# A change to a kernel

A Trainium2 kernel in Tile. Each change is traced through the code before it is run; then its result is given, and at the end why.

## The inputs

From the reference program:

~~~python
D_MODEL = 1024
BATCH = 1
SEQ = 512
DEPTH = 2
DEC_BATCH = 8
DEC_SEQ = 4
PAST_LEN = 4096
PAGE_SIZE = 128
D_PLE = 256
EPS = 1e-6
A_GROUPS = 4
D_A = D_MODEL // 2
A_CH = D_A // A_GROUPS
CHUNK = 128
D_B = D_MODEL // 2
CONV_W = 3
C_GROUPS = 4
D_C = D_MODEL // 2
C_CH = D_C // C_GROUPS
POOL_WINDOWS = (2, 4, 8, 16)
MAX_WIN = 16
N_BRANCH = 3
SPLITS = (D_A, 2 * D_A, 2 * D_A + D_B, 2 * D_A + 2 * D_B, 2 * D_A + 3 * D_B, 2 * D_A + 3 * D_B + D_C)
D_IN_TOTAL = 2 * D_A + 3 * D_B + D_C + N_BRANCH * D_MODEL
D_FF = 2816
kernel_name = 'hybrid_chunkmlp_conv_pool_decoder_step'
_drawn_inputs = setup_inputs
def setup_inputs(seed: int = 0) -> dict:
    key = jax.random.key(seed)
    ks = iter(jax.random.split(key, 48))
    def nrm(shape, scale):
        return jax.random.normal(next(ks), shape, jnp.float32) * scale
    def gain(shape):
        return 1.0 + nrm(shape, 0.05)
    L = DEPTH
    return {
        'x_prompt': nrm((BATCH, SEQ, D_MODEL), 1.0),
        'x_sample': nrm((DEC_BATCH, DEC_SEQ, D_MODEL), 1.0),
        'state_conv': nrm((L, DEC_BATCH, CONV_W - 1, D_B), 1.0),
        'state_pool': nrm((L, DEC_BATCH, MAX_WIN - 1, D_C), 1.0),
        'p_prompt': nrm((L, BATCH, SEQ, D_PLE), 1.0),
        'p_sample': nrm((L, DEC_BATCH, DEC_SEQ, D_PLE), 1.0),
        'g_ffn1': gain((L, D_MODEL)),
        'w_ffn1_up': nrm((L, D_MODEL, 2 * D_FF), D_MODEL ** -0.5),
        'w_ffn1_down': nrm((L, D_FF, D_MODEL), D_FF ** -0.5),
        'g_mix': gain((L, D_MODEL)),
        'w_in': nrm((L, D_MODEL, D_IN_TOTAL), D_MODEL ** -0.5),
        'a_ln_g': gain((L, D_A)),
        'a_ln_b': nrm((L, D_A), 0.02),
        'a_ws': nrm((L, A_GROUPS, CHUNK, CHUNK), 0.5 * CHUNK ** -0.5),
        'a_bs': 1.0 + nrm((L, A_GROUPS, CHUNK), 0.1),
        'a_out': nrm((L, D_A, D_MODEL), D_A ** -0.5),
        'b_conv': nrm((L, CONV_W, D_B), CONV_W ** -0.5),
        'b_out': nrm((L, D_B, D_MODEL), D_B ** -0.5),
        'c_w': nrm((L, C_GROUPS, C_CH, C_CH), C_CH ** -0.5),
        'c_scale': 1.0 + nrm((L, D_C), 0.1),
        'c_out': nrm((L, D_C, D_MODEL), D_C ** -0.5),
        'w_o': nrm((L, D_MODEL, D_MODEL), D_MODEL ** -0.5),
        'g_ffn2': gain((L, D_MODEL)),
        'w_ffn2_up': nrm((L, D_MODEL, 2 * D_FF), D_MODEL ** -0.5),
        'w_ffn2_down': nrm((L, D_FF, D_MODEL), D_FF ** -0.5),
        'g_ple': gain((L, D_MODEL)),
        'w_ple_gate': nrm((L, D_MODEL, D_MODEL), D_MODEL ** -0.5),
        'w_ple_proj': nrm((L, D_PLE, D_MODEL), D_PLE ** -0.5),
        'g_final': gain((D_MODEL,)),
    }
def setup_inputs(seed=0):
    import zlib
    import numpy as np
    out = dict(_drawn_inputs(seed))
    spreads = {}
    factors = {'a_ln_b': 2.895, 'g_ffn2': 2.754, 'g_ple': 20.954}
    for name, (base, spread) in spreads.items():
        noise = np.random.default_rng([zlib.crc32(name.encode()), seed]).standard_normal(out[name].shape)
        drawn = base * np.exp(spread * noise) if base else spread * noise
        out[name] = __import__('jax').numpy.asarray(drawn.astype(out[name].dtype))
    for name, factor in factors.items():
        out[name] = (out[name] * factor).astype(out[name].dtype)
    return out
~~~

## The kernel

This version passes the check below. Parts that the changes do not touch are left out, as marked.

~~~python
from collections import deque
import numpy as np
import concourse.bass as bass
import concourse.tile as tile
from concourse import mybir
F32 = mybir.dt.float32
F32R = mybir.dt.float32r
AF = mybir.ActivationFunctionType
ALU = mybir.AluOpType
PSUM = bass.MemoryType.PSUM
P = 128
L = 2
D = 1024
KD = D // P
SEQ = 512
NS = 8
TS = 4
T = SEQ + NS * TS
HT = T // 2
DFF = 2816
NFF = DFF // P
FF_PARTS = (4, 6, 6, 6)
NPLE = 2
G = 4
EPS = 1e-6
WINS = (2, 4, 8, 16)
LB = 15
CB = 2
PCOLS = LB + SEQ
QCOLS = NS * (LB + TS)
CCOLS = CB + SEQ
UC = 512
UT = UC // P
NSLOT = 85
LOADS = 9
USE_MERGE = 51
AHEAD = 4
MAX_AHEAD = 24
EXTRA = 0, 2, 0, 2, 0, 2, 2, 0
N_PLAIN = 4
RMS_AT = 7, 14
V_TICKS = 9
RMS_AT0 = 8, 1
LAST_AT = 12, 26
TOK0 = T - P
GN_FFN1, GN_MIX, GN_FFN2, GN_PLE = range(4)
PB_GF = L * 4 * KD
PB_CS = PB_GF + KD
PB_CW = PB_CS + L * G
PB_IC = PB_CW + L * 3 * G
PB_N = PB_IC + LB
SI_C = G * NS * CB
SI_N = SI_C + G * NS * LB
SO_CP = 0
SO_CS = SO_CP + G * CB
SO_CN = SO_CS + G * NS * CB
SO_PP = 0
SO_PS = SO_PP + G * LB
SO_PN = SO_PS + G * NS * LB
Z_U, Z_V, Z_B, Z_C, Z_XB, Z_XC, Z_G = 0, 4, 8, 12, 16, 20, 24
PRODUCTS = (("W21", "B11"), ("R2", "T3"), ("R3", "T2"), ("W22", "B21"), ("R1", "T1"), ("W12", "T4"), ("R4", "B22"))
N_WEIGHTS = L * (2 * (D * 2 * DFF + DFF * D) + D * 48 * P + 3 * SEQ * D + G * P * P + 2 * D * D + NPLE * P * D)
def _places(seq):
    places = []
    off = 0
    for i, (kind, spec) in enumerate(seq):
        if kind == "P" or spec[0] == 0:
            u0 = i
            at, off = off, off + P * UC * (1 if kind == "P" else 4)
        places.append((at, u0))
    assert off == N_WEIGHTS
    return places
class Null:
    def __getattr__(self, name):
        return self
    def __call__(self, *a, **k):
        return self
    def __getitem__(self, i):
        return self
NULL = Null()
class Inputs:
    def __init__(self, gain):
        self.gain = gain
        self.sets, self.tiles, self.sl, self.zs, self.fs = [], [], [], [], []
class Kern:
    def __init__(self, nc, ins, outs, sb, pp, plan=None):
        self.nc, self.ins, self.outs = nc, ins, outs
        self.sb = sb
        self.dry = plan is None
        self.seq, self.use = ([], [0]) if self.dry else plan
        self.used = 0
        self.held = ()
        self.keep = False
        self.extra = 0
# ... lines 95 to 98 left out
        self.ps = [pp.tile([P, 2, 512], F32, tag=f"ps{i}", name=f"ps{i}") for i in range(4)]
# ... lines 100 to 105 left out
        self.par = self.mk([P, PB_N], "par")
# ... lines 107 to 110 left out
        self.cso = self.mk([P, SO_CN], "cso")
# ... lines 112 to 118 left out
        self.later = []
# ... lines 120 to 124 left out
    def mk(self, shape, name, dt=F32):
        return self.sb.tile(shape, dt, tag=name, name=name)
    def slot(self, dt=F32, shape=(P, T)):
        self.used += 1
        if self.dry:
            self.use[-1] = max(self.use[-1], self.used)
            return NULL, 0
        return self.alloc(dt, shape)
    def alloc(self, dt, shape=(P, T)):
        i = self.free.popleft()
        self.names += 1
        return self.sb.tile(list(shape), dt, tag=f"s{i}", name=f"s{i}_{self.names}"), i
    def drop(self, *slots):
        self.used -= len(slots)
        if not self.dry:
            self.release(slots)
    def release(self, slots):
        self.free.extend(s[1] for s in slots)
    def bank(self, n=2):
        t = [self.ps[(self.psi + i) % 4] for i in range(n)]
        self.psi += n
        return t
    def tick(self):
        due = [f for n, f in self.later if n <= 1]
        self.later = [(n - 1, f) for n, f in self.later if n > 1]
        for f in due:
            f()
        self.bg_credit += len(self.bg) / self.bg_ticks
        self.bg_ticks = max(1, self.bg_ticks - 1)
        while self.bg and self.bg_credit > 0:
            self.bg_credit -= 1
            self.bg.popleft()()
    def background(self, fs, ticks):
        self.bg.extend(fs)
        self.bg_ticks = ticks
        self.bg_credit = 0
    def flush(self):
        while self.bg or self.later:
            while self.bg:
                self.bg.popleft()()
            self.tick()
    def weight(self, u):
        kind, spec = self.seq[u]
        return (PRODUCTS[spec[0]][0] if kind == "S" else ""), *self.places[u]
    def new_raw(self, w, u0, readers):
        t = self.alloc(F32)
        self.raw[w, u0] = [t, readers]
        return t[0][:, :UC]
    def read_raw(self, w, u0):
        return self.raw[w, u0][0][0][:, :UC]
    def done_raw(self, w, u0):
        r = self.raw[w, u0]
        r[1] -= 1
        if r[1] == 0:
            self.release((r[0],))
            del self.raw[w, u0]
    def load(self, u):
        w, at, u0 = self.weight(u)
        dma = self.nc.sync.dma_start
        def src(i=0, n=1):
            return self.ins["wts"][at:at + P * UC * n].rearrange("(p c) -> p c", c=UC * n)[:, i * UC:(i + 1) * UC]
        if w == "":
# ... lines 187 to 195 left out
    def split_add(self, u):
        w, _, u0 = self.weight(u)
        if w in ("R3", "R4"):
            a, b = ("R1", "W21") if w == "R3" else ("R3", "W22")
            self.nc.vector.tensor_add(self.new_raw(w, u0, 2 if w == "R3" else 1), self.read_raw(a, u0), self.read_raw(b, u0))
            self.done_raw(a, u0)
            self.done_raw(b, u0)
    def split_hi(self, u):
        w, _, u0 = self.weight(u)
        self.ops[u] = a, b = self.alloc(F32R), self.alloc(F32R)
        self.nc.scalar.activation(a[0][:, :UC], self.read_raw(w, u0), AF.Copy)
    def split_lo(self, u):
        w, _, u0 = self.weight(u)
        hi, lo = (t[0][:, :UC] for t in self.ops[u])
        self.nc.vector.tensor_sub(lo, self.read_raw(w, u0), hi.bitcast(F32))
        self.done_raw(w, u0)
    def stage(self, i):
        u = self.n_st[i]
        if i and self.n_st[i - 1] <= u:
            self.stage(i - 1)
        (self.load, self.split_add, self.split_hi, self.split_lo)[i](u)
        self.n_st[i] += 1
# ... lines 218 to 233 left out
        pair = self.ops.pop(self.u)
        self.held = () if self.keep else pair
        return tuple(t[0][:, :UC] for t in pair)
    def fits(self, v):
        return all(self.use[t + 1] + 2 * (v - t + 1) + LOADS + 4 <= NSLOT for t in range(self.u, min(v + 1, len(self.seq))))
    def take(self, name, l, k, m, n=1):
        if self.left == 0:
            entry = ["P", []] if self.dry else self.seq[self.u + 1]
            self.cur = self.unit(entry)
            self.tick()
            self.left = UT
        assert n <= self.left
        o = UT - self.left
        self.left -= n
        if self.dry:
            self.seq[-1][1].extend((name, l, k, m + i) for i in range(n))
        hi, lo = self.cur
        return hi[:, o * P:(o + n) * P], lo[:, o * P:(o + n) * P]
    def mm3(self, ps, w, xs, first, last):
        wh, wl = w
        xh, xl = xs
        for i, (a, b) in enumerate(((wl, xh), (wh, xh), (wh, xl))):
            for h in range(2):
                bh = b[h] if isinstance(b, tuple) else b[:, h * HT:(h + 1) * HT]
                self.nc.tensor.matmul(ps[:, h, :HT], a, bh,
                                      start=first and i == 0, stop=last and i == 2)
    def gemm(self, outs, kouter=False, hooks=()):
        pst = self.bank(len(outs))
        hooks = dict(hooks)
        n = 0
        if kouter:
            order = [(k, i) for k in range(len(outs[0][3])) for i in range(len(outs))]
        else:
            order = [(k, i) for i, o in enumerate(outs) for k in range(len(o[3]))]
        for k, i in order:
            name, l, m, xs, k0 = outs[i]
            self.mm3(pst[i], self.take(name, l, k0 + k, m), xs[k], k == 0, k == len(xs) - 1)
            n += 1
            if n in hooks:
                hooks[n]()
        return pst
    def mm_s(self, ps, w, xs, q, first, last, go_on=False):
        wh, wl = (a[:, q * P:(q + 1) * P] for a in w)
        xh, xl = xs
        for i, (a, b) in enumerate(((wl, xh), (wh, xh), (wh, xl))):
            self.nc.tensor.matmul(ps, a, b, start=first and i == 0, stop=last and i == 2, skip_group_check=go_on)
    def s_unit(self, i, name, l, m1, m2):
        assert self.left == 0
        return self.unit(("S", (i, name, l, m1, m2)))
    @staticmethod
    def pv(ps):
        return ps[:, :, :HT]
    @staticmethod
    def v2(ap):
        return ap.rearrange("p (h c) -> p h c", h=2)
    def split_to(self, src, hi, lo, scale=None):
        nc = self.nc
        if scale is None:
            nc.scalar.activation(hi, src, AF.Copy)
            nc.vector.tensor_sub(lo, src, hi.bitcast(F32))
        else:
            nc.scalar.activation(hi, src, AF.Copy, scale=scale)
            nc.vector.scalar_tensor_tensor(lo, src, scale, hi.bitcast(F32), op0=ALU.mult, op1=ALU.subtract)
    def rpair(self):
        return self.slot(F32R), self.slot(F32R)
    def split_new(self, src, scale=None):
        a, b = self.rpair()
        hi, lo = a[0][:, :], b[0][:, :]
        self.split_to(src, hi, lo, scale)
        return (hi, lo), (a, b)
    def split_later(self, t_, aps, sls, n=1):
        nc = self.nc
        a, b = self.rpair()
        hi, lo, src = a[0][:, :], b[0][:, :], t_[0][:, :]
        nc.scalar.activation(hi, src, AF.Copy)
        aps.append((hi, lo))
        sls.extend((a, b))
        def fin():
            nc.vector.tensor_sub(lo, src, hi.bitcast(F32))
            self.drop(t_)
        if n:
            self.later.append((n, fin))
        return fin
    def gain(self, l, which, m):
        o = (l * 4 + which) * KD + m
        return self.par[:, o:o + 1]
    def sumsq(self, m):
        nc = self.nc
        if m == 0:
            nc.scalar.activation(self.acc[:, :], self.x[m][:, :], AF.Square)
        else:
            s = self.slot()
            nc.scalar.activation(s[0][:, :], self.x[m][:, :], AF.Square)
            nc.vector.tensor_add(self.acc[:, :], self.acc[:, :], s[0][:, :])
            self.drop(s)
    def next_in(self, nxt, ms):
        if nxt.fs:
            for i in ms:
                if i % 2:
                    fs = nxt.fs[i // 2]
                    fs[0]()
                    fs[1]()
                    self.later += [(1 + n, f) for n, f in enumerate(fs[2:])]
        else:
            for i in ms:
                ap, sl = self.split_new(self.x[i][:, :], nxt.gain(i))
                nxt.tiles.append(ap)
                nxt.sl.extend(sl)
        for i in ms:
            self.sumsq(i)
    def s_inputs(self, gain, full):
# ... lines 345 to 347 left out
        sets, tiles, sl, zs = inp.sets, inp.tiles, inp.sl, inp.zs
        def steps(q):
            st = {}
            sets.append({})
            def load():
                st["e"] = [self.slot() for _ in range(2)]
                for i in range(2):
                    m = 2 * q + i
                    e, x = st["e"][i][0][:, :], self.x[m][:, :]
                    if full:
                        nc.vector.scalar_tensor_tensor(e, x, gain(m), self.rstd[:, :], op0=ALU.mult, op1=ALU.mult)
                    else:
                        nc.scalar.activation(e, x, AF.Copy, scale=gain(m))
            def own(hi, lo=None):
                sl.extend((hi, lo) if lo else (hi,))
                return hi[0], (lo or hi)[0]
# ... lines 364 to 383 left out
            def lo_b():
                for src, hi, lo, g in st["b"]:
                    if full:
                        nc.vector.tensor_sub(lo, src, hi.bitcast(F32))
                    else:
                        nc.vector.scalar_tensor_tensor(lo, src, g, hi.bitcast(F32), op0=ALU.mult, op1=ALU.subtract)
            def sums():
                A, E = (e[0] for e in st["e"])
                st["t"] = self.slot()
                B = st["t"][0]
                nc.vector.tensor_sub(B[:, h2], A[:, h2], E[:, h2])
                nc.vector.tensor_sub(B[:, h1], B[:, h2], A[:, h1])
                nc.vector.tensor_sub(A[:, h1], A[:, h1], A[:, h2])
                nc.vector.tensor_add(A[:, h2], E[:, h1], B[:, h1])
                self.drop(st["e"][1])
            def hi_t():
                A, B = st["e"][0][0], st["t"][0]
# ... lines 401 to 412 left out
            def lo_t():
                for src, hi, lo in st["h"]:
                    nc.vector.tensor_sub(lo, src, hi.bitcast(F32))
                self.drop(st["e"][0], st["t"])
# ... lines 417 to 419 left out
        inp.fs = [steps(q) for q in range(KD // 2)]
        return inp
    @staticmethod
    def skew(fs, lo, hi):
        n = len(fs)
        return [fs[d - i + lo][i] for d in range(n + hi - lo) for i in range(lo, hi) if 0 <= d - i + lo < n]
    def tok0(self, i):
        return i * P if i < 4 else TOK0
    def inv_sqrt(self, v, s, r, t):
        nc = self.nc
        nc.scalar.activation(s, v, AF.Sqrt)
        nc.vector.reciprocal(r, s)
        nc.vector.tensor_mul(t, r, r)
        nc.vector.tensor_mul(t, t, v)
        nc.vector.tensor_scalar(t, t, -0.5, 1.5, op0=ALU.mult, op1=ALU.add)
        nc.vector.tensor_mul(r, r, t)
    def tok(self, i):
        return slice(i * P, min((i + 1) * P, T))
    def rms_sum(self, ps, i0=0, i1=5):
        nc = self.nc
        for i in range(i0, i1):
            t0 = self.tok0(i)
            nc.tensor.matmul(ps[:, i:i + 1], self.acc[:, t0:t0 + P], self.ones[:, 0:1], start=True, stop=True)
        v, s, r, t = (self.cols[:, o + i0:o + i1] for o in (0, 8, 16, 24))
        nc.vector.tensor_scalar(v, ps[:, i0:i1], 1.0 / D, EPS, op0=ALU.mult, op1=ALU.add)
        self.inv_sqrt(v, s, r, t)
        self.diag = self.slot()
        for i in range(i0, i1):
            w = self.tok(i)
            nc.vector.tensor_scalar_mul(self.diag[0][:, w], self.ident[:, P - (w.stop - w.start):], self.cols[:, 16 + i:17 + i])
    def rms_bc(self, ps, i0=0, i1=5):
        nc = self.nc
        for i in range(i0, i1):
            w = self.tok(i)
            o = ps[:, 0, w] if i < 4 else ps[:, 1, :T - SEQ]
            nc.tensor.matmul(o, self.ones[:, :], self.diag[0][:, w], start=True, stop=True)
        a, b = i0 * P, min(i1 * P, SEQ)
        nc.scalar.activation(self.rstd[:, a:b], ps[:, 0, a:b], AF.Copy)
        if i1 == 5:
            nc.scalar.activation(self.rstd[:, SEQ:], ps[:, 1, :T - SEQ], AF.Copy)
        self.drop(self.diag)
    def rms_hooks(self, then=None):
        st = {}
        start, self.start = self.start, False
        def first():
            st["ps"], = self.bank(1)
            self.rms_sum(st["ps"][:, 0, :])
            if start:
                self.later.append((RMS_AT0[1], second))
        def second():
            self.rms_bc(st["ps"])
            if then:
                self.background(*then)
        if start:
            self.later.append((RMS_AT0[0], first))
            return ()
        return tuple(zip(RMS_AT, (first, second)))
    def scaled(self, ps):
        t = self.slot()
        self.nc.vector.tensor_mul(self.v2(t[0][:, :]), self.pv(ps), self.v2(self.rstd[:, :]))
        return t
    def ring_bank(self):
        n = self.psi
        self.psi += 1
        return self.ps[n % 4][:, n // 4 % 2, :]
    def s_pair(self, name, l, m1, m2, sets, s1, s2, last=None):
        nc = self.nc
        h1, h2 = slice(0, HT), slice(HT, T)
        a, b = s1[0], s2[0]
        X, Y, Z, V = (self.ring_bank()[:, :HT] for _ in range(4))
        self.psi += 1
        bank = {"W21": X, "R2": Y, "R3": X, "W22": Z, "R1": X, "W12": V, "R4": X}
        for i, (w, x) in enumerate(PRODUCTS):
            bk = bank[w]
            wt = self.s_unit(i, name, l, m1, m2)
            new = w in ("W21", "R2", "W22", "W12")
            for q, xs in enumerate(sets):
                self.mm_s(bk, wt, xs[x], q, new and q == 0, q == len(sets) - 1, not new)
            if w == "W21":
                nc.scalar.activation(b[:, h1], X, AF.Copy)
            elif w == "R3":
                nc.scalar.activation(a[:, h2], X, AF.Copy)
                nc.vector.tensor_sub(a[:, h1], Y, a[:, h2])
            elif w == "W22":
                nc.vector.tensor_add(b[:, h1], Z, b[:, h1])
            elif w == "R1":
                nc.scalar.activation(b[:, h2], X, AF.Copy)
                nc.vector.tensor_sub(a[:, h2], Y, b[:, h2])
            elif w == "W12":
                nc.vector.tensor_add(a[:, h1], V, a[:, h1])
            elif w == "R4":
                if last:
                    last(b[:, h2], X)
                else:
                    nc.scalar.activation(b[:, h2], X, AF.Copy)
            self.tick()
    def ff_group(self, up, l, j, inp, first, plain, hs, hsl):
        nc = self.nc
        t_, o_ = self.slot(), self.slot()
        t, o = t_[0], o_[0]
        a, b = self.rpair()
        hi, lo = a[0][:, :], b[0][:, :]
        hs.append((hi, lo))
        hsl.extend((a, b))
        def dz():
            nc.scalar.activation(t[:, :], t[:, :], AF.Silu)
        def d1():
            nc.vector.tensor_mul(o[:, :], o[:, :], t[:, :])
        def d2():
            nc.scalar.activation(hi, o[:, :], AF.Copy)
        def d3():
            nc.vector.tensor_sub(lo, o[:, :], hi.bitcast(F32))
            self.drop(t_, o_)
        def d0():
            nc.vector.tensor_mul(t[:, :], t[:, :], self.rstd[:, :])
        def dr():
            nc.vector.tensor_mul(o[:, :], o[:, :], self.rstd[:, :])
# ... lines 537 to 541 left out
            def s0():
                nc.scalar.activation(self.v2(t[:, :]), self.pv(pg), AF.Copy)
                nc.scalar.activation(self.v2(o[:, :]), self.pv(pu), AF.Copy)
            def e0():
                nc.vector.tensor_mul(self.v2(t[:, :]), self.pv(pg), self.v2(self.rstd[:, :]))
            def e1():
                nc.vector.tensor_mul(self.v2(o[:, :]), self.pv(pu), self.v2(t[:, :]))
# ... lines 549 to 558 left out
        self.later += [(1 + i, f) for i, f in enumerate(fin) if f]
    def ffn(self, l, which, inp, nxt, tail=None):
        nc = self.nc
        up, dn = f"w_ffn{which}_up", f"w_ffn{which}_down"
        plain = N_PLAIN if self.start else 1
        def down(m, hs, hsl, j0, last=False):
            pst = self.gemm([(dn, l, m, hs, j0), (dn, l, m + 1, hs, j0)], kouter=last and m == 0)
            for i in range(2):
                xm = self.v2(self.x[m + i][:, :])
                nc.vector.scalar_tensor_tensor(xm, self.pv(pst[i]), 0.5, xm, op0=ALU.mult, op1=ALU.add)
            if last:
                self.next_in(nxt, (m, m + 1))
                if m == 0 and tail:
                    tail()
            if m == KD - 2:
                self.drop(*hsl)
# ... lines 575 to 592 left out
        self.extra = EXTRA[1]
        while todo:
            down(*todo.popleft(), last=True)
    def layer_consts(self, l):
        nc = self.nc
        q = nc.gpsimd
        nc.sync.dma_start(out=self.wst[:, :, :], in_=self.ins["wst"][l])
        nc.sync.dma_start(out=self.wsd[:, :, :], in_=self.ins["wsd"][l])
        q.affine_select(self.wst[:, :, :], self.wst[:, :, :], pattern=[[0, G], [1, P]],
                        compare_op=ALU.is_ge, fill=0.0, base=0, channel_multiplier=-1)
        q.affine_select(self.wsd[:, :, :], self.wsd[:, :, :], pattern=[[0, G], [1, NS * TS]],
                        compare_op=ALU.is_ge, fill=0.0, base=P - NS * TS, channel_multiplier=-1)
        wsd4 = self.wsd[:, :, :].rearrange("p g (n t) -> p g n t", t=TS)
        q.affine_select(wsd4, wsd4, pattern=[[0, G], [-TS, NS], [0, TS]],
                        compare_op=ALU.is_ge, fill=0.0, base=-(P - NS * TS), channel_multiplier=1)
    @staticmethod
    def nt(ap, t):
        return ap.rearrange("p (n t) -> p n t", t=t)
    def to_seq(self, ps, buf, sbuf, lb):
        nc = self.nc
        r = self.rstd
        n1 = SEQ - HT
        sv = self.nt(sbuf, lb + TS)
        parts = ((buf[:, lb:lb + HT], ps[:, 0, :HT], r[:, :HT]),
                 (buf[:, lb + HT:lb + SEQ], ps[:, 1, :n1], r[:, HT:SEQ]),
                 (sv[:, :, lb:], self.nt(ps[:, 1, n1:HT], TS), self.nt(r[:, SEQ:], TS)))
        for o, i, f in parts:
            nc.vector.tensor_mul(o, i, f)
        return sv
    def mix(self, l, inp, nxt):
        nc = self.nc
# ... lines 624 to 627 left out
        sets, xr, sl = full.sets, full.tiles, full.sl
        steps = self.skew(full.fs, 0, 3) + self.skew(full.fs, 3, 6)
        def W(z):
            return ("w_in", l, z, xg, 0)
        def pair(z1, z2, f=None):
            s1, s2 = self.slot(), self.slot()
            self.s_pair("w_in", l, z1, z2, sets, s1, s2, (lambda out, ps: nc.scalar.activation(out, ps, f)) if f else None)
            if f:
                nc.scalar.activation(s2[0][:, :HT], s2[0][:, :HT], f)
                nc.scalar.activation(s1[0][:, :], s1[0][:, :], f)
            return s1, s2
        yb, yb_s, conv = [], [], {}
        def conv_in(j, c_, x_, z_=None):
            c, x = c_[0], x_[0]
            sv = self.nt(self.cst[:, :], CB + TS)
            xp, xs_ = (z_[0][:, :SEQ], self.nt(z_[0][:, SEQ:T], TS)) if z_ else (x[:, CB:CCOLS], sv[:, :, CB:])
            nc.vector.memset(x[:, :CB], 0.0)
            nc.vector.tensor_mul(x[:, CB:CCOLS], xp, c[:, :SEQ])
            nc.vector.tensor_mul(sv[:, :, CB:], xs_, self.nt(c[:, SEQ:T], TS))
            if z_:
                self.drop(z_)
            o = j * NS * CB
            nc.scalar.activation(self.cso[:, SO_CP + j * CB:SO_CP + (j + 1) * CB], x[:, CCOLS - CB:CCOLS], AF.Copy)
            o = SO_CS + j * NS * CB
            nc.scalar.activation(self.nt(self.cso[:, o:o + NS * CB], CB), sv[:, :, TS:], AF.Copy)
            ys = self.nt(c[:, SEQ:T], TS)
            for k in range(3):
                o = PB_CW + (l * 3 + k) * G + j
                wk = self.par[:, o:o + 1]
                if k == 0:
                    nc.scalar.activation(c[:, :SEQ], x[:, 0:SEQ], AF.Copy, scale=wk)
                    nc.scalar.activation(ys, sv[:, :, 0:TS], AF.Copy, scale=wk)
                else:
                    nc.vector.scalar_tensor_tensor(c[:, :SEQ], x[:, k:k + SEQ], wk, c[:, :SEQ], op0=ALU.mult, op1=ALU.add)
                    nc.vector.scalar_tensor_tensor(ys, sv[:, :, k:k + TS], wk, ys, op0=ALU.mult, op1=ALU.add)
            self.drop(x_)
            conv[j] = c_
        def conv_state(j):
            sv = self.nt(self.cst[:, :], CB + TS)
            o = j * NS * CB
            nc.scalar.activation(sv[:, :, :CB], self.nt(st_in[0][:, o:o + NS * CB], CB), AF.Copy)
        def conv_x(j, ps):
            x_ = self.slot()
            self.to_seq(ps, x_[0], self.cst[:, :], CB)
            conv_state(j)
            return x_
        def gate_b(j, b_):
            b = b_[0]
            nc.vector.tensor_mul(b[:, :], b[:, :], conv[j][0][:, :])
            self.drop(conv.pop(j))
            self.split_later(b_, yb, yb_s)
        self.extra = EXTRA[2]
        pc, px = self.gemm([W(Z_C), W(Z_XB)], kouter=True, hooks=self.rms_hooks(then=(steps, V_TICKS)))
        conv_in(0, self.scaled(pc), conv_x(0, px))
        def row(name):
            t = self.slot()
            nc.gpsimd.dma_start(out=t[0][:, :SEQ], in_=self.ins[name][l:l + 1, :].partition_broadcast(P))
            return t
# ... lines 686 to 688 left out
        vb = [vslots[i // 2][:, i % 2, :] for i in range(5)]
        self.extra = EXTRA[3]
        vs = [self.slot() for _ in range(5)]
        vt = [s[0] for s in vs]
        mv = self.mv
        def v_in(i):
            nc.scalar.activation(vt[i][:, :SEQ], vb[i], AF.Gelu_apprx_tanh, scale=self.cols[:, 16 + i:17 + i])
            nc.vector.bn_stats(mv[:, i, 2:8], vt[i][:, :SEQ])
            nc.vector.bn_aggr(mv[:, i, 0:2], mv[:, i, 2:8])
        def v_stat():
            cv = mv[:, :, 2]
            nc.vector.tensor_scalar_add(cv, mv[:, :, 1], EPS)
            self.inv_sqrt(cv, mv[:, :, 3], mv[:, :, 4], mv[:, :, 5])
        def v_norm(i):
            t = vt[i][:, :SEQ]
            nc.vector.tensor_scalar(t, t, mv[:, i, 0:1], mv[:, i, 4:5], op0=ALU.subtract, op1=ALU.mult)
            nc.vector.tensor_mul(t, t, rows[0][0][:, :SEQ])
        def v_bias(i):
            t = vt[i][:, :SEQ]
            nc.vector.tensor_add(t, t, rows[1][0][:, :SEQ])
            if i == 4:
                nc.gpsimd.dma_start(out=self.outs["cv"][l], in_=vt[4][P - NS * TS:, :SEQ])
                self.drop(rows[0], rows[1])
        def v_mm(k, w, i):
            wh, wl = w
            xh, xl = xg[k]
            t0 = self.tok0(i)
            for q, (a, b) in enumerate(((xh, wl), (xh, wh), (xl, wh))):
                nc.tensor.matmul(vb[i], a[:, t0:t0 + P], b, start=(k == 0 and q == 0), stop=(k == KD - 1 and q == 2))
        for k in range(KD - 1):
            w = self.take("w_in", l, k, Z_V, 4)
            for i in range(5):
                v_mm(k, w, i)
        w = self.take("w_in", l, KD - 1, Z_V, 4)
        for i in range(5):
            v_mm(KD - 1, w, i)
            v_in(i)
        while self.bg:
            self.bg.popleft()()
        self.drop(*xs)
        for j in range(1, G):
            c_, z_ = pair(Z_C + j, Z_XB + j)
            conv_state(j)
            conv_in(j, c_, self.slot(), z_)
        for j in range(0, G, 2):
            for i, b_ in enumerate(pair(Z_B + j, Z_B + j + 1)):
                gate_b(j + i, b_)
        macc, merged, merged_s = [], [], []
        def merge(m):
            a, b = self.rpair()
            hi, lo, src = a[0][:, :], b[0][:, :], macc[m][0][:, :]
            merged.append((hi, lo))
            merged_s.extend((a, b))
            def fin():
                nc.vector.tensor_sub(lo, src, hi.bitcast(F32))
                self.drop(macc[m])
            self.later += [(1, lambda: nc.scalar.activation(hi, src, AF.Copy)), (2, fin)]
        def branch(br, ys, wn, mid=None):
            for m in range(0, KD, 2):
                ts = pair(Z_G + br * KD + m, Z_G + br * KD + m + 1, AF.Sigmoid)
                if m == 0 and mid:
                    mid()
                for i, t_ in enumerate(ts):
                    t = t_[0]
                    py, = self.gemm([(wn, l, m + i, ys, 0)])
                    nc.vector.tensor_mul(self.v2(t[:, :]), self.pv(py), self.v2(t[:, :]))
                    if len(macc) < KD:
                        macc.append(t_)
                        continue
                    mc = macc[m + i][0]
                    nc.vector.tensor_add(mc[:, :], mc[:, :], t[:, :])
                    self.drop(t_)
                    if br == 0 and self.used < USE_MERGE and len(merged) == m + i:
                        merge(m + i)
        def conv_done():
            nc.gpsimd.dma_start(out=self.outs["co"][l], in_=self.cso[:, :])
        self.flush()
        self.background([v_stat] + [lambda i=i, f=f: f(i) for i in range(5) for f in (v_norm, v_bias)], 30)
        self.extra = EXTRA[4]
        branch(1, yb, "b_out", conv_done)
        self.drop(*yb_s)
        pooled, pooled_s = {}, {}
        st_po = self.slot()
        po = st_po[0]
        def pool_in(j, z_, st):
            st["sl"] = [self.slot() for _ in range(4)]
            buf, sm = st["sl"][0][0], st["sl"][3][0]
            nc.vector.memset(buf[:, :LB], 0.0)
            sv = st["sv"] = self.nt(sm[:, :QCOLS], LB + TS)
            nc.scalar.activation(buf[:, LB:PCOLS], z_[0][:, :SEQ], AF.Copy)
            nc.scalar.activation(sv[:, :, LB:], self.nt(z_[0][:, SEQ:T], TS), AF.Copy)
            self.drop(z_)
            o = SI_C + j * NS * LB
            nc.scalar.activation(sv[:, :, :LB], self.nt(st_in[0][:, o:o + NS * LB], LB), AF.Copy)
            nc.scalar.activation(po[:, SO_PP + j * LB:SO_PP + (j + 1) * LB], buf[:, PCOLS - LB:PCOLS], AF.Copy)
            o = SO_PS + j * NS * LB
            nc.scalar.activation(self.nt(po[:, o:o + NS * LB], LB), sv[:, :, TS:], AF.Copy)
        def pool_steps(j, z_):
            win = WINS[j]
            st = {}
            def begin():
                pool_in(j, z_, st)
                buf, ta, tb, sm = (t[0] for t in st["sl"])
                st["cur"] = buf, sm[:, :QCOLS], 1
                st["tmp"] = [(ta, sm[:, QCOLS:2 * QCOLS]), (tb, sm[:, 2 * QCOLS:3 * QCOLS])]
            def double():
                cur, scur, w = st["cur"]
                nx, snx = st["tmp"][0]
                st["tmp"].reverse()
                nc.vector.tensor_add(nx[:, 2 * w - 1:PCOLS], cur[:, 2 * w - 1:PCOLS], cur[:, w - 1:PCOLS - w])
                nc.vector.tensor_add(snx[:, 2 * w - 1:QCOLS], scur[:, 2 * w - 1:QCOLS], scur[:, w - 1:QCOLS - w])
                st["cur"] = nx, snx, 2 * w
            def mean():
                cur, scur, _ = st["cur"]
                buf, out = st["sl"][0][0], st["tmp"][0][0]
                cs = self.nt(scur, LB + TS)
                nc.vector.scalar_tensor_tensor(out[:, :SEQ], cur[:, LB:PCOLS], 1.0 / win, buf[:, LB:PCOLS],
                                               op0=ALU.mult, op1=ALU.subtract)
                nc.vector.scalar_tensor_tensor(self.nt(out[:, SEQ:T], TS), cs[:, :, LB:], 1.0 / win,
                                               st["sv"][:, :, LB:], op0=ALU.mult, op1=ALU.subtract)
                h = win - 1
                nc.vector.tensor_mul(out[:, :h], cur[:, LB:LB + h], self.par[:, PB_IC:PB_IC + h])
                nc.vector.tensor_sub(out[:, :h], out[:, :h], buf[:, LB:LB + h])
                st["o"] = next(t for t in st["sl"] if t[0] is out)
                self.drop(*(t for t in st["sl"] if t is not st["o"]))
            return [begin] + [double] * (win.bit_length() - 1) + [mean, lambda: pool_out(j, st)]
        def pool_out(j, st):
            pooled[j], pooled_s[j] = [], []
            self.split_later(st["o"], pooled[j], pooled_s[j])
            if len(pooled) == G:
                nc.gpsimd.dma_start(out=self.outs["po"][l], in_=po[:, :SO_PN])
                self.drop(st_po, st_in)
        yc, yc_s = [], []
        def c_mix():
            fin = None
            for j in range(G):
                pc, = self.gemm([("c_w", l, 0, pooled[j], j)])
                t_ = self.slot()
                o = PB_CS + l * G + j
                nc.vector.tensor_scalar_mul(self.v2(t_[0][:, :]), self.pv(pc), self.par[:, o:o + 1])
                self.drop(*pooled_s[j])
                if fin:
                    fin()
                fin = self.split_later(t_, yc, yc_s, 0)
            fin()
        def pool_pair(j):
            z1, z2 = pair(Z_XC + j, Z_XC + j + 1)
            return pool_steps(j + 1, z2) + pool_steps(j, z1)
        self.flush()
        self.background(pool_pair(2), 14)
        fs = pool_pair(0)
        self.flush()
        self.background(fs, 12)
        us = []
        def u_in(j):
            us.extend(pair(Z_U + j, Z_U + j + 1, AF.Gelu_apprx_tanh))
        u_in(0)
        def c_mid():
            self.flush()
            c_mix()
        branch(2, yc, "c_out", c_mid)
        self.drop(*yc_s)
        ya, ya_s = [], []
        def spatial(g):
            pm, = self.bank(1)
            gc = slice(g * P, (g + 1) * P)
            for n in range(4):
                nc.tensor.matmul(pm[:, 0, n * P:(n + 1) * P], vt[n][:, gc], self.wst[:, g, :], start=True, stop=True)
            s0 = P - NS * TS
            nc.tensor.matmul(pm[:, 1, :NS * TS], vt[4][s0:, gc], self.wsd[s0:, g, :], start=True, stop=True)
            t_ = self.slot()
            t = t_[0]
            bs = rows[0][0][:, gc]
            nc.vector.tensor_add(self.nt(t[:, :SEQ], P), self.nt(pm[:, 0, :], P), bs.unsqueeze(1).to_broadcast([P, 4, P]))
            nc.vector.tensor_add(self.nt(t[:, SEQ:T], TS), self.nt(pm[:, 1, :NS * TS], TS),
                                 bs[:, :TS].unsqueeze(1).to_broadcast([P, NS, TS]))
            nc.vector.tensor_mul(t[:, :], t[:, :], us[g][0][:, :])
            self.drop(us[g])
            self.split_later(t_, ya, ya_s)
            if g == G - 1:
                self.drop(rows[0], *vs)
                if l + 1 < L:
                    self.layer_consts(l + 1)
        self.flush()
        rows[:] = [row("a_bs")]
        u_in(2)
        for g in range(G):
            spatial(g)
        branch(0, ya, "a_out")
        self.drop(*ya_s)
        self.drop(*sl)
        for m in range(len(merged), KD):
            merge(m)
        self.flush()
        self.extra = EXTRA[5]
        for m in range(0, KD, 2):
            pst = self.gemm([("w_o", l, m, merged, 0), ("w_o", l, m + 1, merged, 0)], kouter=(m == 0))
            for i in range(2):
                xm = self.x[m + i]
                nc.vector.tensor_add(self.v2(xm[:, :]), self.pv(pst[i]), self.v2(xm[:, :]))
            self.next_in(nxt, (m, m + 1))
        self.drop(*merged_s)
    def ple_inputs(self, l):
        nc = self.nc
        self.pp_in = ([], [])
        for k in range(NPLE):
            t = self.slot()
            nc.gpsimd.dma_start(out=t[0][:, :], in_=self.ins["pT"][l, k])
            ap, sl = self.split_new(t[0][:, :])
            self.pp_in[0].append(ap)
            self.pp_in[1].extend(sl)
            self.drop(t)
    def ple(self, l, inp, nxt):
# ... lines 902 to 904 left out
        def gate(m, ps):
            t_ = self.scaled(ps)
            nc.scalar.activation(t_[0][:, :], t_[0][:, :], AF.Sigmoid)
            return t_
        def proj(m, t_):
            py, = self.gemm([("w_ple_proj", l, m, pp, 0)])
            t = t_[0]
            nc.vector.tensor_mul(self.v2(t[:, :]), self.pv(py), self.v2(t[:, :]))
            nc.vector.tensor_add(self.x[m][:, :], self.x[m][:, :], t[:, :])
            self.drop(t_)
            self.next_in(nxt, (m,))
        def W(m):
            return ("w_ple_gate", l, m, xg, 0)
        self.extra = EXTRA[6]
# ... lines 919 to 921 left out
        ts = [gate(m, ps) for m, ps in ((0, p0), (1, p1), (2, p2))]
# ... lines 923 to 929 left out
    def ple_last(self, l, inp):
# ... lines 931 to 933 left out
        self.extra = EXTRA[6]
        self.keep = True
        wg, wp, ts = {}, {}, {}
        parts = ((0, 2), (2, 5))
        rms = {}
        def span(h):
            return slice(parts[h][0] * P, min(parts[h][1] * P, T))
        def mm(ps, w, xs, c, first, last):
            for i, (a, b) in enumerate(((w[1], xs[0]), (w[0], xs[0]), (w[0], xs[1]))):
                nc.tensor.matmul(ps, a, b[:, c], start=first and i == 0, stop=last and i == 2)
        def acc_mm(h, store, name, m, xs):
            pst, = self.bank(1)
            c = span(h)
            ps = pst[:, 0, :c.stop - c.start]
            for k in range(len(xs)):
                if h == 0:
                    store[k, m] = self.take(name, l, k, m)
                mm(ps, store[k, m], xs[k], c, k == 0, k == len(xs) - 1)
            return ps
        def gate(h, m, ps=None):
            c = span(h)
            if ps is None:
                ps = acc_mm(h, wg, "w_ple_gate", m, xg)
            t_ = ts[h, m] = self.slot()
            t = t_[0][:, c]
            nc.vector.tensor_mul(t, ps, self.rstd[:, c])
            nc.scalar.activation(t, t, AF.Sigmoid)
# ... lines 961 to 973 left out
        def norm_sum(h):
            rms[h], = self.bank(1)
            self.rms_sum(rms[h][:, 0, :], *parts[h])
        def norm_bc(h):
            self.rms_bc(rms[h], *parts[h])
        def out(h, m):
            c = span(h)
            t = self.slot()
            nc.vector.scalar_tensor_tensor(t[0][:, c], self.x[m][:, c], self.par[:, PB_GF + m:PB_GF + m + 1],
                                           self.rstd[:, c], op0=ALU.mult, op1=ALU.mult)
            (nc.scalar if m % 2 else nc.sync).dma_start(out=self.outs["yT"][m][:, c], in_=t[0][:, c])
            self.drop(t)
# ... lines 986 to 1023 left out
        def gain(l, which):
            return lambda m: self.gain(l, which, m)
# ... lines 1026 to 1049 left out
def _plan():
    k = Kern(NULL, NULL, NULL, NULL, NULL)
    k.run()
    return k.seq, k.use
def _layout(inputs, seq):
    a = {k: np.asarray(v) for k, v in inputs.items()}
    f32 = np.float32
    def block(name, l, k, m):
        if name == "c_w":
            return a[name][l, k + m]
        return a[name][l, k * P:(k + 1) * P, m * P:(m + 1) * P]
# ... lines 1061 to 1076 left out
    par = np.concatenate([
# ... lines 1078 to 1081 left out
        np.tile((1.0 / np.arange(1, LB + 1)).astype(f32), (P, 1)),
# ... lines 1083 to 1087 left out
    wsd = np.tile(ws[:, :, :TS, :TS].transpose(0, 3, 1, 2), (1, P // TS, 1, NS))
# ... lines 1089 to 1094 left out
_IN = {
# ... lines 1096 to 1098 left out
_OUT = {"yT": (KD, P, T), "co": (L, P, SO_CN), "po": (L, P, SO_PN), "cv": (L, NS * TS, SEQ)}
def kernel(**inputs):
# ... lines 1101 to 1104 left out
    ins = {n: nc.dram_tensor(f"in_{n}", s, F32, kind="ExternalInput").ap() for n, s in _IN.items()}
    outs = {n: nc.dram_tensor(f"out_{n}", s, F32, kind="ExternalOutput").ap() for n, s in _OUT.items()}
    with tile.TileContext(nc) as tc:
        with tc.tile_pool(name="sb", bufs=1) as sb, tc.tile_pool(name="pp", bufs=1, space=PSUM) as pp:
# ... lines 1109 to 1114 left out
    def state(st, o, b, t):
        s = st[:, :, o:o + G * b * t].reshape(L, P, G, b, t)
        return np.ascontiguousarray(s.transpose(0, 3, 4, 2, 1)).reshape(L, b, t, G * P)
# ... lines 1118 to 1124 left out
~~~

## The check

Each version is built for the chip and then run in the instruction-level simulator with its race detector on. The run must end, and the outputs must be finite and agree with the reference within bounds. A version can fail by a data race, a semaphore race, a deadlock, NaN or inf, wrong values, a read of memory that it has not written, or a refusal by the build. The simulator fills memory that was never written with NaN and refuses most reads of bytes that still belong to an earlier tile. Tile gives a tile its slot at its first write; tiles of one tag take their slots in the order in which the code first writes them, while other ready work may be reordered; a deadlock over slots is found when the kernel is built. The race detector takes semaphore waits and drains, with what follows from them, as order. Queue order serves between TensorE's matmuls and transposes, except in the row-tile case below; on another engine it does not order a compute instruction's write after an earlier compute instruction's read, whatever the distance. It also counts as data races, when nothing orders them, two engines on one PSUM bank and 32-partition quadrant, reads included; two matmuls from different row tiles of one tiling mode into one bank and quadrant; and two Pool instructions in which different Q7 cores both read or both write the same 16 partitions, the cores being counted from each operand's start partition. A wait on an engine's compute instruction covers its earlier compute instructions. Most reads of SBUF or PSUM bytes last written under another tensor's name are refused, padding included.

## Change 1, to the kernel above

~~~diff
--- before.py
+++ after.py
@@ -301,19 +301,25 @@
         hi, lo = a[0][:, :], b[0][:, :]
         self.split_to(src, hi, lo, scale)
         return (hi, lo), (a, b)
-    def split_later(self, t_, aps, sls, n=1):
+    def split_later(self, t_, aps, sls, wait=0):
         nc = self.nc
         a, b = self.rpair()
         hi, lo, src = a[0][:, :], b[0][:, :], t_[0][:, :]
-        nc.scalar.activation(hi, src, AF.Copy)
         aps.append((hi, lo))
         sls.extend((a, b))
+        def first():
+            nc.scalar.activation(hi, src, AF.Copy)
         def fin():
             nc.vector.tensor_sub(lo, src, hi.bitcast(F32))
             self.drop(t_)
-        if n:
-            self.later.append((n, fin))
-        return fin
+        if wait is None:
+            first()
+            return fin
+        if wait:
+            self.later.append((wait, first))
+        else:
+            first()
+        self.later.append((wait + 1, fin))
     def gain(self, l, which, m):
         o = (l * 4 + which) * KD + m
         return self.par[:, o:o + 1]
@@ -634,34 +640,36 @@
             self.s_pair("w_in", l, z1, z2, sets, s1, s2, (lambda out, ps: nc.scalar.activation(out, ps, f)) if f else None)
             if f:
                 nc.scalar.activation(s2[0][:, :HT], s2[0][:, :HT], f)
-                nc.scalar.activation(s1[0][:, :], s1[0][:, :], f)
+                self.later.append((1, lambda: nc.scalar.activation(s1[0][:, :], s1[0][:, :], f)))
             return s1, s2
         yb, yb_s, conv = [], [], {}
         def conv_in(j, c_, x_, z_=None):
             c, x = c_[0], x_[0]
             sv = self.nt(self.cst[:, :], CB + TS)
             xp, xs_ = (z_[0][:, :SEQ], self.nt(z_[0][:, SEQ:T], TS)) if z_ else (x[:, CB:CCOLS], sv[:, :, CB:])
-            nc.vector.memset(x[:, :CB], 0.0)
-            nc.vector.tensor_mul(x[:, CB:CCOLS], xp, c[:, :SEQ])
-            nc.vector.tensor_mul(sv[:, :, CB:], xs_, self.nt(c[:, SEQ:T], TS))
-            if z_:
-                self.drop(z_)
-            o = j * NS * CB
-            nc.scalar.activation(self.cso[:, SO_CP + j * CB:SO_CP + (j + 1) * CB], x[:, CCOLS - CB:CCOLS], AF.Copy)
-            o = SO_CS + j * NS * CB
-            nc.scalar.activation(self.nt(self.cso[:, o:o + NS * CB], CB), sv[:, :, TS:], AF.Copy)
             ys = self.nt(c[:, SEQ:T], TS)
-            for k in range(3):
-                o = PB_CW + (l * 3 + k) * G + j
-                wk = self.par[:, o:o + 1]
-                if k == 0:
-                    nc.scalar.activation(c[:, :SEQ], x[:, 0:SEQ], AF.Copy, scale=wk)
-                    nc.scalar.activation(ys, sv[:, :, 0:TS], AF.Copy, scale=wk)
-                else:
-                    nc.vector.scalar_tensor_tensor(c[:, :SEQ], x[:, k:k + SEQ], wk, c[:, :SEQ], op0=ALU.mult, op1=ALU.add)
-                    nc.vector.scalar_tensor_tensor(ys, sv[:, :, k:k + TS], wk, ys, op0=ALU.mult, op1=ALU.add)
-            self.drop(x_)
             conv[j] = c_
+            def tap(k):
+                return self.par[:, PB_CW + (l * 3 + k) * G + j:PB_CW + (l * 3 + k) * G + j + 1]
+            def product():
+                nc.vector.memset(x[:, :CB], 0.0)
+                nc.vector.tensor_mul(x[:, CB:CCOLS], xp, c[:, :SEQ])
+                nc.vector.tensor_mul(sv[:, :, CB:], xs_, self.nt(c[:, SEQ:T], TS))
+                if z_:
+                    self.drop(z_)
+            def first_tap():
+                nc.scalar.activation(c[:, :SEQ], x[:, 0:SEQ], AF.Copy, scale=tap(0))
+                nc.scalar.activation(ys, sv[:, :, 0:TS], AF.Copy, scale=tap(0))
+                nc.scalar.activation(self.cso[:, SO_CP + j * CB:SO_CP + (j + 1) * CB], x[:, CCOLS - CB:CCOLS], AF.Copy)
+                o = SO_CS + j * NS * CB
+                nc.scalar.activation(self.nt(self.cso[:, o:o + NS * CB], CB), sv[:, :, TS:], AF.Copy)
+            def other_taps():
+                for k in (1, 2):
+                    nc.vector.scalar_tensor_tensor(c[:, :SEQ], x[:, k:k + SEQ], tap(k), c[:, :SEQ], op0=ALU.mult, op1=ALU.add)
+                    nc.vector.scalar_tensor_tensor(ys, sv[:, :, k:k + TS], tap(k), ys, op0=ALU.mult, op1=ALU.add)
+                self.drop(x_)
+            product()
+            self.later += [(1, first_tap), (2, other_taps)]
         def conv_state(j):
             sv = self.nt(self.cst[:, :], CB + TS)
             o = j * NS * CB
@@ -675,7 +683,7 @@
             b = b_[0]
             nc.vector.tensor_mul(b[:, :], b[:, :], conv[j][0][:, :])
             self.drop(conv.pop(j))
-            self.split_later(b_, yb, yb_s)
+            self.split_later(b_, yb, yb_s, 1)
         self.extra = EXTRA[2]
         pc, px = self.gemm([W(Z_C), W(Z_XB)], kouter=True, hooks=self.rms_hooks(then=(steps, V_TICKS)))
         conv_in(0, self.scaled(pc), conv_x(0, px))
@@ -720,7 +728,7 @@
             for i in range(5):
                 v_mm(k, w, i)
         w = self.take("w_in", l, KD - 1, Z_V, 4)
-        for i in range(5):
+        for i in (0, 2, 4, 1, 3):
             v_mm(KD - 1, w, i)
             v_in(i)
         while self.bg:
@@ -743,30 +751,23 @@
                 nc.vector.tensor_sub(lo, src, hi.bitcast(F32))
                 self.drop(macc[m])
             self.later += [(1, lambda: nc.scalar.activation(hi, src, AF.Copy)), (2, fin)]
-        def branch(br, ys, wn, mid=None):
-            for m in range(0, KD, 2):
-                ts = pair(Z_G + br * KD + m, Z_G + br * KD + m + 1, AF.Sigmoid)
-                if m == 0 and mid:
-                    mid()
-                for i, t_ in enumerate(ts):
-                    t = t_[0]
-                    py, = self.gemm([(wn, l, m + i, ys, 0)])
-                    nc.vector.tensor_mul(self.v2(t[:, :]), self.pv(py), self.v2(t[:, :]))
-                    if len(macc) < KD:
-                        macc.append(t_)
-                        continue
-                    mc = macc[m + i][0]
-                    nc.vector.tensor_add(mc[:, :], mc[:, :], t[:, :])
-                    self.drop(t_)
-                    if br == 0 and self.used < USE_MERGE and len(merged) == m + i:
-                        merge(m + i)
+        def gates(br, m):
+            return pair(Z_G + br * KD + m, Z_G + br * KD + m + 1, AF.Sigmoid)
+        def branch_out(br, m, ts, ys, wn):
+            for i, t_ in enumerate(ts):
+                t = t_[0]
+                py, = self.gemm([(wn, l, m + i, ys, 0)])
+                nc.vector.tensor_mul(self.v2(t[:, :]), self.pv(py), self.v2(t[:, :]))
+                if len(macc) < KD:
+                    macc.append(t_)
+                    continue
+                mc = macc[m + i][0]
+                nc.vector.tensor_add(mc[:, :], mc[:, :], t[:, :])
+                self.drop(t_)
+                if br == 2 and self.used < USE_MERGE and len(merged) == m + i:
+                    merge(m + i)
         def conv_done():
             nc.gpsimd.dma_start(out=self.outs["co"][l], in_=self.cso[:, :])
-        self.flush()
-        self.background([v_stat] + [lambda i=i, f=f: f(i) for i in range(5) for f in (v_norm, v_bias)], 30)
-        self.extra = EXTRA[4]
-        branch(1, yb, "b_out", conv_done)
-        self.drop(*yb_s)
         pooled, pooled_s = {}, {}
         st_po = self.slot()
         po = st_po[0]
@@ -811,7 +812,7 @@
                 nc.vector.tensor_sub(out[:, :h], out[:, :h], buf[:, LB:LB + h])
                 st["o"] = next(t for t in st["sl"] if t[0] is out)
                 self.drop(*(t for t in st["sl"] if t is not st["o"]))
-            return [begin] + [double] * (win.bit_length() - 1) + [mean, lambda: pool_out(j, st)]
+            return [begin] + [double] * (win.bit_length() - 1) + [mean, lambda: None, lambda: pool_out(j, st)]
         def pool_out(j, st):
             pooled[j], pooled_s[j] = [], []
             self.split_later(st["o"], pooled[j], pooled_s[j])
@@ -829,25 +830,22 @@
                 self.drop(*pooled_s[j])
                 if fin:
                     fin()
-                fin = self.split_later(t_, yc, yc_s, 0)
+                fin = self.split_later(t_, yc, yc_s, None)
             fin()
         def pool_pair(j):
             z1, z2 = pair(Z_XC + j, Z_XC + j + 1)
             return pool_steps(j + 1, z2) + pool_steps(j, z1)
         self.flush()
-        self.background(pool_pair(2), 14)
-        fs = pool_pair(0)
-        self.flush()
-        self.background(fs, 12)
+        self.background([v_stat] + [lambda i=i, f=f: f(i) for i in range(5) for f in (v_norm, v_bias)], 18)
+        self.extra = EXTRA[4]
+        for m in range(0, KD, 2):
+            branch_out(1, m, gates(1, m), yb, "b_out")
+            if m == 0:
+                conv_done()
+        self.drop(*yb_s)
         us = []
         def u_in(j):
             us.extend(pair(Z_U + j, Z_U + j + 1, AF.Gelu_apprx_tanh))
-        u_in(0)
-        def c_mid():
-            self.flush()
-            c_mix()
-        branch(2, yc, "c_out", c_mid)
-        self.drop(*yc_s)
         ya, ya_s = [], []
         def spatial(g):
             pm, = self.bank(1)
@@ -864,18 +862,36 @@
                                  bs[:, :TS].unsqueeze(1).to_broadcast([P, NS, TS]))
             nc.vector.tensor_mul(t[:, :], t[:, :], us[g][0][:, :])
             self.drop(us[g])
-            self.split_later(t_, ya, ya_s)
+            self.split_later(t_, ya, ya_s, 1 + g)
             if g == G - 1:
                 self.drop(rows[0], *vs)
                 if l + 1 < L:
                     self.layer_consts(l + 1)
         self.flush()
         rows[:] = [row("a_bs")]
+        u_in(0)
         u_in(2)
+        self.flush()
         for g in range(G):
             spatial(g)
-        branch(0, ya, "a_out")
+        ts = gates(0, 0)
+        for m in range(0, KD, 2):
+            nx = gates(0, m + 2) if m + 2 < KD else None
+            branch_out(0, m, ts, ya, "a_out")
+            ts = nx
+            if m == 0:
+                self.background(pool_pair(2), 18)
+            if m == 4:
+                self.background(pool_pair(0), 14)
         self.drop(*ya_s)
+        ts = gates(2, 0)
+        self.flush()
+        c_mix()
+        for m in range(0, KD, 2):
+            nx = gates(2, m + 2) if m + 2 < KD else None
+            branch_out(2, m, ts, yc, "c_out")
+            ts = nx
+        self.drop(*yc_s)
         self.drop(*sl)
         for m in range(len(merged), KD):
             merge(m)
~~~

### Trace

1. Hunks in order.
 - `split_later`: `n` becomes `wait`; the ScalarE copy may be deferred. Touches hi/lo slots and `self.later`.
 - `pair`: the activation of `s1` goes to `self.later` at 1 tick.
 - `conv_in`: split into `product` (now), `first_tap` (1 tick), `other_taps` (2 ticks). Touches `cst`, `cso`, `c_`, `x_`.
 - `gate_b`: wait 1.
 - The last `v_mm`/`v_in` loop runs 0, 2, 4, 1, 3 over five PSUM banks.
 - `branch` becomes `gates` and `branch_out`; merging moves to branch 2.
 - Pool lists gain an empty step; `c_mix` passes `None`.
 - Order becomes branch 1, u, spatial, branch 0 with pooling behind it, `c_mix`, branch 2. Background tick counts change.

2. `split_later`. With the default `wait=0`, `first()` runs at once and `fin` goes in at 1, which is what the old `n=1` did. With `None`, `fin` is returned, as the old 0 did; `c_mix` calls each `fin` one trip later and the last after the loop. With `wait=1`, `first` is due at tick 1 and `fin` at tick 2. `hi, lo, src` are locals of each call, so no late binding.

3. Does a deferred first write upset slot order? `rpair()` takes two indices from `self.free` at the call. They do not return to `free` until `drop`, so no other tile of that tag can be written in between. The previous tile of the tag was dropped before this alloc. The danger left is an access to a tile after its `drop`; steps 4 to 9 look for one.

4. `pair` with `f`: is `s1` read before its sigmoid? Branch 1: `gates(1, m)` ends with `s_pair`, where `self.left == 0` was asserted by `s_unit`. `branch_out` calls `gemm`, whose first `take` finds `left == 0` and calls `self.tick()` before any matmul. The entry has n = 1, so it runs there, ahead of `tensor_mul(self.v2(t), self.pv(py), ...)`. Branches 0 and 2: each `gates` is followed by the seven ticks of the next `gates`, by a `flush`, or, for m = 6, by the takes of `branch_out(.., 4, ..)`. `us`: `u_in(2)` is followed by `self.flush()`. All closed. `s1` and `f` are parameters or locals of that `pair` call.

5. `conv_in(0)`: `conv_x(0, px)` fills `x_` and `cst`, then `product` multiplies in place. `first_tap` overwrites `c[:, :SEQ]`; could that precede the product's read of `c`? No: `product()` is called before the append. The takes over Z_V give eight ticks, so both entries run there. For j = 1: `pair` gives seven ticks, so the taps of j = 0 have read `cst` before `conv_state(1)` rewrites it; j = 2 and j = 3 likewise. After j = 3, `pair(Z_B, Z_B+1)` ticks seven times, so `conv[3]` is complete before any `gate_b`. `z_` is dropped in `product`, and `xp`, `xs_` are used nowhere later. `x_` is dropped in `other_taps`, its last reader. x columns 0..513 are written by the memset and the product; `x[:, 2:2+SEQ]` ends at 514.

6. `cso`: the columns of j = 3 are written in `first_tap`, due during the Z_B pairs; `conv_done()` is emitted after `branch_out(1, 0, ...)`. Every column is written before the DMA, and Tile orders the DMA against layer 1's rewrite.

7. `gate_b` with wait 1: j = 0, 1 resolve in the next pair. j = 2, 3 stay queued until `self.flush()`, which stands before branch 1, and `flush` loops while `self.later` is non-empty. `yb` is whole before `b_out`.

8. V order: `vb[i] = vslots[i // 2][:, i % 2, :]`, each 512 fp32, one 2 KiB bank. i = 0, 2, 4, 1, 3 covers each index once; each group has stop at k = 7, q = 2, and `v_in(i)` follows its own `v_mm`. The next matmuls write banks other than the one just read by ScalarE, which the Trainium skill's page on PSUM allows; Tile inserts waits for any same-bank pair of two engines within a tile. `v_stat` reads all five only in the background after the flush.

9. Background of 11 functions over 18 ticks: branch 1 ticks 4 × (7 + 2) = 36 times, then `self.flush()`. `v_bias(4)` drops the old rows before `rows[:] = [row("a_bs")]`. `spatial` reads normalised `vt`, all done. `drop(rows[0], *vs)` at g = 3 follows the last matmul on `vt` and the last read of `bs`. The deferred splits of `spatial` touch only `t_`; g = 3 has `first` at 4 and `fin` at 5. `gates(0, 0)` alone gives seven ticks, so `ya` is whole. `us[g]` is dropped after its multiply.

10. Pooling: at m = 0, `pool_pair(2)` runs its pair and then queues steps for j = 3 and 2; at m = 4, `pool_pair(0)` adds 1 and 0, appended in order. `pool_out` for j = 0 is last, so `len(pooled) == G` occurs once all four `pool_in` wrote `po`: 60 + 480 = 540 columns = SO_PN. `st_in` is dropped there, after its last read. `gates(2, 0)` and `self.flush()` precede `c_mix`, so pooled hi and lo both exist. The empty lambda costs only a step.

11. Weight units: a_out, b_out and c_out take 8 blocks per m pair, two units of UT = 4; `c_w` takes 4, one unit. So `left` is 0 at every `s_unit`. The set of pairs is unchanged (3 conv, 2 B, 12 gates, 2 pool, 2 U), so `off == N_WEIGHTS` holds. Order comes from the dry run, and `used`, `later` and `bg` advance alike there, so the `USE_MERGE` test agrees.

12. Slots. `hi_b`, `hi_t` and `s_inputs` are partly left out; seven products with hi and lo halves suggest about 7 slots per q, 28 in `sl`. In `spatial` at g = 3: 28 + state 2 + macc 8 + vs 5 + row 1 + ya 8 + t_ 4 + us 1 = 57. In branch 0: 28 + 2 + macc 8 + ya 8 + gates 4, plus a pooling pair, its four buffers and earlier pooled halves: about 58 to 62. The old order held vs, pooled 8, macc and us together, a similar sum. `fits` leaves LOADS + 4 + 2 = 15 beside use, so up to 70 costs no prefetch room and 85 is not near. The exact total cannot be formed.

13. PSUM ring: `s_pair` takes four consecutive `psi`, hence four different tiles, whatever the start. All its results leave PSUM within it, so postponing `branch_out` behind another `gates` leaves nothing pending in a bank. No deferred function of `mix` issues a matmul. The K = 32 matmul at rows 96..127 writes `pm[:, 1, :32]`, which VectorE evacuates before another TensorE write to that bank.

14. Merge: branch 2 is now last, and `mc` is complete when `merge(m + i)` is queued; `fin` drops `macc[m]` after its own read. The remaining merges and a `flush` precede `w_o`. Summation order 1, 0, 2 changes only rounding.

15. Forecast: nothing found reads early or after a drop. The riskiest access is the multiply on `s1` in branch 1, closed by `self.tick()` in the first `take`. What remains uncertain is the slot peak, with room by the estimate. A pass is expected.

Verdict before the run: it passes the check (chance of passing: 87 in 100).

### Result

The version passed the check.

## Why change 1 passed

A near version deadlocked:

~~~text
DeadlockException: Deadlock detected!
Tile s66_1138_7238 (needed by I-7259, InstActivation from kernel.py::505) is waiting for a slot of tag 's66' of pool 'sb' (bufs=1); all of that tag's slots are held by s66_1102_7048.
Tile s51_1160_7371 (needed by I-7372, InstDMACopy from kernel.py::190) is waiting for a slot of tag 's51' of pool 'sb' (bufs=1); all of that tag's slots are held by s51_1118_7133.
If the tiles on a line above must be live at the same time, raise bufs= for their tag or give some of them another tag.
  line 1122, in kernel: with tile.TileContext(nc) as tc:
~~~

From that version to this one:

~~~diff
--- before.py
+++ after.py
@@ -872,4 +872,5 @@
         u_in(0)
         u_in(2)
+        self.flush()
         for g in range(G):
             spatial(g)
~~~

The easiest place to break is `us[2]`. `u_in(2)` ends in `pair`, which only queues the Gelu of its first slot: `self.later.append((1, lambda: nc.scalar.activation(s1[0][:, :], s1[0][:, :], f)))`. `spatial` calls `self.bank(1)` and never `take`, so nothing ticks across its four calls. The added `self.flush()` empties `self.later`; `u_in(0)`'s entry already ran in `u_in(2)`'s seven ticks and the background was flushed earlier, so that line places this one Gelu before `spatial(2)`.

Without it, `spatial(2)` multiplies by the raw product, then `self.drop(us[g])` puts the index back in `free`. The Gelu comes at the first `self.tick()` of `gates(0, 0)`, after that pair's `nc.scalar.activation(b[:, h1], X, AF.Copy)`. If that slot was handed out again and first written before that tick, the new tile's first write precedes the old tile's last access.

The message fits: an activation waits for tag `s66`, held by `s66_1102_7048`. Its `kernel.py::505` counts, by the printed line markers and the six lines that the first hunk adds, to the copy into `b[:, h1]` in `s_pair`, so the waiter is a pair's second slot. It gives no source line for the holder; the added line moves only the Gelu of `us[2]`, which makes that tile the holder. The `s51` line, a waiting DMA copy, is likely a consequence. The rule, that a slot passes on only after the old tile's last access, comes from Tile and the message. The missing Gelu would also give wrong values; not run.

On a chip. No chip run of this version is shown, and a pass in the simulator leaves that open.

The trace in hindsight. The decisive step is 4, on `us`: "`u_in(2)` is followed by `self.flush()`", the very line whose absence deadlocked; step 3 had named the danger, an access after `drop`. One inference does not follow, step 12's "up to 70 costs no prefetch room": `fits` also adds `2 * (v - t + 1)`, so at a use of 70 its sum already fails at `v = t + 1`, with 70 + 4 + 13 = 87 against 85. Step 12 also rests on left-out lines and a guess ("suggest about 7 slots per q"); its sums of 57 and 15 recount, though 57 counts `us[3]` beside the last `ya` pair, which is taken only after `us[3]` is dropped. Steps 8 and 13 assume what left-out lines define or order, the `vslots` and the `start` flag. Step 15 named the branch 1 multiply as riskiest; the near run points to `us[2]`, already closed in step 4. The pass settles the slot peak that step 12 could not total.

To carry over. When a change defers a write to a tick queue, find for each consumer the tick or flush between them, and check especially stretches that never tick and that drop the slot before the deferred access.
